# Redistribution of the sixteen single-tile top-k rounds of query tile 3 between the projection steps and the first half's attention slots

A Trainium2 kernel in raw Bass, reviewed for correctness before it was run.

## The reference

~~~python
import jax, jax.numpy as jnp
from jax import lax
import numpy as np
D_MODEL = 1024
BATCH = 1
SEQ = 1024
DEPTH = 2
N_HEADS_A = 8
HEAD_DIM = 64
WIDTH_A = N_HEADS_A * HEAD_DIM
N_IDX_HEADS = 8
IDX_DIM = 32
TOPK_MAX = 256
Q_BLOCK = 128
IDX_SCALE = (N_IDX_HEADS ** -0.5) * (IDX_DIM ** -0.5)
N_GROUPS_B = 8
GROUP_DIM_B = 64
WIDTH_B = N_GROUPS_B * GROUP_DIM_B
CHUNK = 128
IN_SPLITS = (WIDTH_A, HEAD_DIM, HEAD_DIM, N_IDX_HEADS * IDX_DIM, IDX_DIM, N_IDX_HEADS, WIDTH_B, WIDTH_B)
IN_WIDTH = WIDTH_A + 2 * HEAD_DIM + N_IDX_HEADS * IDX_DIM + IDX_DIM + N_IDX_HEADS + 2 * WIDTH_B
CONV_WIDTH = 31
D_FF = 4 * D_MODEL
ROPE_THETA = 10000.0
EPS = 1e-6
N_EVEN = (DEPTH + 1) // 2
N_ODD = DEPTH // 2
kernel_name = "hybrid_dsa_gmlp_conformer_block"
def rms_norm(x, g):
    xf = x.astype(jnp.float32)
    y = xf * lax.rsqrt(jnp.mean(xf * xf, axis=-1, keepdims=True) + EPS)
    return (y * g.astype(jnp.float32)).astype(x.dtype)
def rope(x, positions):
    d = x.shape[-1]
    half = d // 2
    inv_freq = ROPE_THETA ** (-jnp.arange(half, dtype=jnp.float32) * 2.0 / d)
    ang = positions.astype(jnp.float32)[..., None] * inv_freq
    cos = jnp.cos(ang)[:, :, None, :]
    sin = jnp.sin(ang)[:, :, None, :]
    xf = x.astype(jnp.float32)
    x1, x2 = xf[..., :half], xf[..., half:]
    out = jnp.concatenate([x1 * cos - x2 * sin, x2 * cos + x1 * sin], axis=-1)
    return out.astype(x.dtype)
def split_columns(z, sizes):
    outs, start = [], 0
    for s in sizes:
        outs.append(z[..., start:start + s])
        start += s
    return outs
def dsa_attention(q, k, v, qi, ki, wi):
    B, S = q.shape[0], q.shape[1]
    topk = min(TOPK_MAX, S // 4)
    nb = S // Q_BLOCK
    key_pos = jnp.arange(S)
    ki32 = ki.astype(jnp.float32)
    def to_blocks(a):
        return a.reshape((B, nb, Q_BLOCK) + a.shape[2:]).swapaxes(0, 1)
    def block_fn(args):
        blk, qb, qib, wib = args
        t = blk * Q_BLOCK + jnp.arange(Q_BLOCK)
        causal = key_pos[None, :] <= t[:, None]
        logits = jnp.einsum('bqhe,bse->bqhs', qib.astype(jnp.float32), ki32)
        score = jnp.einsum('bqh,bqhs->bqs', wib.astype(jnp.float32), jax.nn.relu(logits))
        score = jnp.where(causal[None], score, -jnp.inf)
        _, idx = lax.top_k(score, topk)
        k_sel = jax.vmap(lambda kk, ii: kk[ii])(k, idx)
        v_sel = jax.vmap(lambda vv, ii: vv[ii])(v, idx)
        valid = idx <= t[None, :, None]
        att = jnp.einsum('bqhd,bqkd->bqhk', qb.astype(jnp.float32),
                         k_sel.astype(jnp.float32)) * (HEAD_DIM ** -0.5)
        att = jnp.where(valid[:, :, None, :], att, -jnp.inf)
        p = jax.nn.softmax(att, axis=-1)
        out = jnp.einsum('bqhk,bqkd->bqhd', p, v_sel.astype(jnp.float32))
        return out.astype(qb.dtype)
    out = lax.map(block_fn, (jnp.arange(nb), to_blocks(q), to_blocks(qi), to_blocks(wi)))
    return out.swapaxes(0, 1).reshape(B, S, -1)
def spatial_gating(uv, g_v, w_s, b_s):
    B, S = uv.shape[0], uv.shape[1]
    u, vv = uv[..., :WIDTH_B], uv[..., WIDTH_B:]
    vv = rms_norm(vv, g_v)
    vv = vv.reshape(B, S // CHUNK, CHUNK, N_GROUPS_B, GROUP_DIM_B)
    w = w_s * jnp.tril(jnp.ones((CHUNK, CHUNK), dtype=w_s.dtype))[None]
    sv = jnp.einsum('gij,bcjgd->bcigd', w, vv) + b_s.T[None, None, :, :, None]
    return u * sv.reshape(B, S, WIDTH_B)
def even_layer(x, positions, g_norm, w_in, g_q, g_k, g_kidx, g_vb, w_s, b_s, w_out):
    B, S, _ = x.shape
    h = rms_norm(x, g_norm)
    z = h @ w_in
    q, k, v, qi, ki, wi, u, vb = split_columns(z, IN_SPLITS)
    q = rope(rms_norm(q.reshape(B, S, N_HEADS_A, HEAD_DIM), g_q), positions)
    k = rope(rms_norm(k, g_k)[:, :, None, :], positions)[:, :, 0]
    qi = rope(qi.reshape(B, S, N_IDX_HEADS, IDX_DIM), positions)
    ki = rope(rms_norm(ki, g_kidx)[:, :, None, :], positions)[:, :, 0]
    wi = wi * IDX_SCALE
    a_out = dsa_attention(q, k, v, qi, ki, wi)
    b_out = spatial_gating(jax.nn.gelu(jnp.concatenate([u, vb], axis=-1)), g_vb, w_s, b_s)
    return x + jnp.concatenate([a_out, b_out], axis=-1) @ w_out
def odd_layer(x, g_norm, w_pw1, w_dw, b_dw, g_conv, w_pw2):
    h = rms_norm(x, g_norm)
    z = h @ w_pw1
    y = z[..., :D_MODEL] * jax.nn.sigmoid(z[..., D_MODEL:])
    y = lax.conv_general_dilated(
        y, w_dw[:, None, :].astype(y.dtype), window_strides=(1,),
        padding=[(CONV_WIDTH - 1, 0)], dimension_numbers=('NWC', 'WIO', 'NWC'),
        feature_group_count=D_MODEL) + b_dw
    y = jax.nn.silu(rms_norm(y, g_conv))
    return x + y @ w_pw2
def channel_mixer(x, g_norm, w1, w2):
    h = rms_norm(x, g_norm)
    return x + jnp.square(jax.nn.relu(h @ w1)) @ w2
def setup_inputs(seed: int = 0) -> dict:
    key = jax.random.key(seed)
    ks = jax.random.split(key, 24)
    f32 = jnp.float32
    nrm = lambda k, shape, scale: jax.random.normal(k, shape, f32) * scale
    gain = lambda k, shape: 1.0 + 0.05 * jax.random.normal(k, shape, f32)
    x = jax.random.normal(ks[0], (BATCH, SEQ, D_MODEL), f32)
    offs = jax.random.randint(ks[1], (BATCH, 1), 0, 1024, dtype=jnp.int32)
    positions = (offs + jnp.arange(SEQ, dtype=jnp.int32)[None, :]).astype(jnp.int32)
    return {
        "x": x,
        "positions": positions,
        "ev_g_norm": gain(ks[2], (N_EVEN, D_MODEL)),
        "ev_w_in": nrm(ks[3], (N_EVEN, D_MODEL, IN_WIDTH), D_MODEL ** -0.5),
        "ev_g_q": gain(ks[4], (N_EVEN, HEAD_DIM)),
        "ev_g_k": gain(ks[5], (N_EVEN, HEAD_DIM)),
        "ev_g_kidx": gain(ks[6], (N_EVEN, IDX_DIM)),
        "ev_g_vb": gain(ks[7], (N_EVEN, WIDTH_B)),
        "ev_w_s": nrm(ks[8], (N_EVEN, N_GROUPS_B, CHUNK, CHUNK), 0.5 * CHUNK ** -0.5),
        "ev_b_s": 1.0 + nrm(ks[9], (N_EVEN, N_GROUPS_B, CHUNK), 0.05),
        "ev_w_out": nrm(ks[10], (N_EVEN, WIDTH_A + WIDTH_B, D_MODEL), (WIDTH_A + WIDTH_B) ** -0.5),
        "od_g_norm": gain(ks[11], (N_ODD, D_MODEL)),
        "od_w_pw1": nrm(ks[12], (N_ODD, D_MODEL, 2 * D_MODEL), D_MODEL ** -0.5),
        "od_w_dw": nrm(ks[13], (N_ODD, CONV_WIDTH, D_MODEL), CONV_WIDTH ** -0.5),
        "od_b_dw": nrm(ks[14], (N_ODD, D_MODEL), 0.01),
        "od_g_conv": gain(ks[15], (N_ODD, D_MODEL)),
        "od_w_pw2": nrm(ks[16], (N_ODD, D_MODEL, D_MODEL), D_MODEL ** -0.5),
        "ff_g_norm": gain(ks[17], (DEPTH, D_MODEL)),
        "ff_w1": nrm(ks[18], (DEPTH, D_MODEL, D_FF), D_MODEL ** -0.5),
        "ff_w2": nrm(ks[19], (DEPTH, D_FF, D_MODEL), 0.5 * D_FF ** -0.5),
    }
def reference(x, positions, ev_g_norm, ev_w_in, ev_g_q, ev_g_k, ev_g_kidx, ev_g_vb,
              ev_w_s, ev_b_s, ev_w_out, od_g_norm, od_w_pw1, od_w_dw, od_b_dw,
              od_g_conv, od_w_pw2, ff_g_norm, ff_w1, ff_w2):
    for layer in range(DEPTH):
        i = layer // 2
        if layer % 2 == 0:
            x = even_layer(x, positions, ev_g_norm[i], ev_w_in[i], ev_g_q[i], ev_g_k[i],
                           ev_g_kidx[i], ev_g_vb[i], ev_w_s[i], ev_b_s[i], ev_w_out[i])
        else:
            x = odd_layer(x, od_g_norm[i], od_w_pw1[i], od_w_dw[i], od_b_dw[i],
                          od_g_conv[i], od_w_pw2[i])
        x = channel_mixer(x, ff_g_norm[layer], ff_w1[layer], ff_w2[layer])
    return x
_drawn_inputs = setup_inputs
def setup_inputs(seed=0):
    import zlib
    import numpy as np
    out = dict(_drawn_inputs(seed))
    spreads = {}
    factors = {'ev_g_q': 8.0,
     'ev_g_k': 8.0,
     'ev_g_kidx': 5.064,
     'ev_g_vb': 7.143,
     'od_b_dw': 6.855,
     'ev_b_s': 4.107,
     'od_g_norm': 3.249,
     'od_g_conv': 3.043}
    for name, (base, spread) in spreads.items():
        noise = np.random.default_rng([zlib.crc32(name.encode()), seed]).standard_normal(out[name].shape)
        drawn = base * np.exp(spread * noise) if base else spread * noise
        out[name] = __import__('jax').numpy.asarray(drawn.astype(out[name].dtype))
    for name, factor in factors.items():
        out[name] = (out[name] * factor).astype(out[name].dtype)
    return out
~~~

## The kernel before

This version passed the check below.

Parts that the change does not touch are left out, as marked.

~~~python
from contextlib import ExitStack
import numpy as np
import concourse.bass as bass
from concourse import mybir
ALU = mybir.AluOpType
ACT = mybir.ActivationFunctionType
F32 = mybir.dt.float32
F32R = mybir.dt.float32r
I32 = mybir.dt.int32
AX_X = mybir.AxisListType.X
P = 128
SEQ = 1024
D = 1024
KT = D // P
HALF = 512
HT = HALF // P
HEADS, HD = 8, 64
IH, ID = 8, 32
TOPK = 256
ROUNDS = TOPK // 8
GROUPS, GD = 8, 64
IDX_SCALE = (IH ** -0.5) * (ID ** -0.5)
CONV = 31
EPS = 1e-6
K0, QI0, WI0, V0 = 0, 96, 352, 360
KH = HD // 2 + ID // 2
C0 = 424
CHUNK_COLS = [C0, 512, 512, 512]
KV, QC, UC, VC = range(4)
ORDER = ((KV, QC, UC, VC), (KV, UC, VC, QC))
NSTEP = 32
NEG = -1e30
TAKEN = -3e38
G_EV, G_FF0, G_OD, G_CONV, G_FF1, B_DW = range(6)
ZB = 16
WOUT, FF0, PW1, PW2, FF1 = ZB, ZB + 8, ZB + 72, ZB + 88, ZB + 96
EARLY = (2, 3, 6, 7)
SOLO = 2
NBLOCK = ZB + 160
STAGES = [("wout", 0, WOUT, 8), ("ff0", 0, FF0, 64), ("wout", 1, WOUT, 8), ("pw1", 0, PW1, 16),
          ("ff0", 1, FF0, 64), ("pw1", 1, PW1, 16),
          ("pw2", 0, PW2, 8), ("ff1", 0, FF1, 16 * SOLO), ("pw2", 1, PW2, 8), ("ff1", 1, FF1, 16 * SOLO)]
FIRST = {}
_n = 0
for _name, _half, _block, _count in STAGES:
    FIRST[_name, _half] = _n
    _n += _count
NUNIT = _n
AHEAD = 3
NORM_AT, Q_AT = (3, 2), 6
CAT_AT = ((2, 5), (1, 4))
LAST_CAT_AT = 7
def cats_at(half, a):
    t, h = a // 8, a % 8
    found = [(t - 1, g) for g in range(2) if h == CAT_AT[half][g] and t % 4]
    if h == LAST_CAT_AT and t % 4 == 3:
        found.append((t, 0))
    return found
IN_FLIGHT = (4, 2)
KEYS_TURN = {(5, 3): 0, (6, 1): 1, (6, 7): 2, (7, 6): 3, (19, 1): 4, (20, 1): 5, (21, 1): 6, (22, 1): 7}
QI_TURN = {(7, 2): 2, (8, 6): 3, (20, 7): 4, (24, 0): 5}
LOGIT_PLAN = {8: 4, 9: 4, 10: 4, 11: 4, **{at: 3 for at in range(21, 31)}, 31: 2}
LATE = 6
QI_LATE = {25: 6, 27: 7}
TOPK_PLAN = {11: 1, 12: 1, 13: 1, 14: 1, 15: 1, 18: 1, 24: 1, 25: 1}
TOPK_BESIDE = (12, 13, 14, 15, 20, 21, 22, 23)
LEFT_OUT = P // 8
assert sum(TOPK_PLAN.values()) + len(TOPK_BESIDE) == LEFT_OUT
TOPK_ALONE = (26, 26, 27, 27, 28, 29, 30)
TOPK_HEADS = (16, 18, 21)
STEPS_01 = 2 * (LEFT_OUT + ROUNDS)
X_SQUARES = {9: (0, 1), 10: (2, 3, 4), 11: (5, 6, 7)}
SPATIAL_AT = {(14, -1): 0, (15, -1): 1, (16, -1): 2, (19, -1): 3, (26, 0): 4, (27, 2): 5, (28, 2): 6, (29, -1): 7}
Q_FIRST = (29, -1)
SLOTS_AT = {(29, 2): 0, (29, 5): 1, (30, 0): 2, (30, 3): 3, (30, 6): 4, (31, 0): 5, (31, 3): 6, (31, 6): 7}
QI_ROTATE = {4: 2, 6: 3, 19: 4, 20: 5, 27: 6, 28: 7}
Q_ROTATE = {8: 0, 11: 1, 29: 2, 31: 3}
LOGIT_TILES = [(t, h, c0, min(c0 + HALF, P * (t + 1))) for t in range(2, 8) for h in range(IH)
               for c0 in range(0, P * (t + 1), HALF)]
def chunk_of(s):
    return ORDER[s // 16][s // 4 % 4]
def processed(s):
    return {3: 4, 4: 3}.get(s, s)
def step_of(c, t):
    return 16 * (t // 4) + 4 * ORDER[t // 4].index(c) + t % 4
def turned_at(half, a):
    if a in (32, 33, 34) and half:
        return 32 if a == 32 else None
    b = a - 2 if half else a - 1 if a <= HEADS else a - 3
    first = 32 * half if half or a <= HEADS else HEADS
    return b if first <= b < 32 * half + 32 else None
def summed_at(half, a):
    if a in (34, 35) and half:
        return 32 if a == 34 else None
    b = a - 3 if half else a - 2 if a <= HEADS + 1 else a - 4
    first = 32 * half if half or a <= HEADS + 1 else HEADS
    return b if first <= b < 32 * half + 32 else None
def slots_of(half):
    return range(32 * half, 32 * half + 36 - half)
def units_behind(s):
    return {0: (s + 4, s + 5), 1: (s + 5,), 2: (s + 5,), 3: ()}[s % 4] if 4 <= s < NSTEP - 4 else ()
def events(s):
    plan = LOGIT_PLAN.get(s, 0)
    first = sum(n for at, n in LOGIT_PLAN.items() if at < s)
    found = [(k, 0, "k", t) for (at, k), t in KEYS_TURN.items() if at == s]
    found += [(k, 1, "qi", t) for (at, k), t in QI_TURN.items() if at == s]
    found += [(KT - 1 - (plan - 1 - n) * KT // plan - 2 * (s == NSTEP - 1), 2, "logit", first + n) for n in range(plan)]
    found += [(k, 3, "first_queries", 0) for at, k in (Q_FIRST,) if at == s]
    found += [(k, 4, "slot", a) for (at, k), a in SLOTS_AT.items() if at == s]
    return sorted(found, key=lambda e: e[:2])
TOPK_BEFORE = {sum(IH * ((t + 4) // 4) for t in range(2, 6)) - back: n for back, n in {6: 2, 5: 1, 3: 1, 2: 1, 1: 1}.items()}
assert len(TOPK_ALONE) + sum(TOPK_BEFORE.values()) + len(TOPK_HEADS) == ROUNDS - LEFT_OUT
def late_logits(m):
    return range(LOGITS[LATE] + 4 * m, LOGITS[LATE] + 4 * m + 4)
def transposition_groups():
    groups = []
    for s in range(NSTEP):
        for _, _, kind, t in events(s):
            if kind in ("k", "qi"):
                groups += [(kind, t, g) for g in range(1 + (kind == "qi"))]
    for half in range(2):
        groups += [("q", 4 * half, 0), ("q", 4 * half, 1)]
        for a in slots_of(half):
            t, h = a // 8, a % 8
            if a < 32 * half + 32:
                groups += [("cat", *c) for c in cats_at(half, a)]
                if h == Q_AT and t % 4 < 3:
                    groups += [("q", t + 1, 0), ("q", t + 1, 1)]
                if a in QI_LATE:
                    groups += [("qi", QI_LATE[a], 0), ("qi", QI_LATE[a], 1)]
            b = turned_at(half, a)
            if b is not None:
                groups += [("p", b, g) for g in range((b // 8 + 4) // 4)]
        groups += [("cat", 4 * half + 3, 1)]
    return {key: n for n, key in enumerate(groups)}
TR = transposition_groups()
CATS = [n for key, n in TR.items() if key[0] == "cat"]
LOGITS = [0, 0, 0]
for _t in range(2, 8):
    LOGITS.append(LOGITS[-1] + IH * ((_t + 4) // 4))
UPS = {("ff0", 0): 0, ("ff0", 1): 32, ("ff1", 0): 64, ("ff1", 1): 64 + 8 * SOLO}
HIDDEN = 64 + 16 * SOLO
def chunks_of(stage):
    return range(SOLO if stage == "ff1" else 4)
PAIRED = range(SOLO, 4)
TERMS = 7
A11, A12, S1, S2, S3, A22, S4 = range(TERMS)
STAGE_STEPS = 4 * TERMS
PAIRED_STAGES = 2 * len(PAIRED)
PAIRED_STEPS = PAIRED_STAGES * STAGE_STEPS
READS = {A11: ((0, 0),), A12: ((0, 1),), S1: ((1, 0), (1, 1)), S2: ((0, 0),), S3: ((0, 0), (1, 0)), A22: ((1, 1),),
         S4: ((0, 1),)}
W_SUMS = (S1, S2, S3, S4)
B_SUMS = (S1, S2, S3, A22)
STARTS = (A11, A12, S1)
COPIED = (A11, S1, S2, A22)
W_AHEAD = 6
def term_of(g):
    return g // 4 % TERMS
W_LOADS = [(m, FF1 + 16 * PAIRED[2 * m // STAGE_STEPS // 2] + 8 * (2 * m // STAGE_STEPS % 2) + 2 * m % 4 + 4 * lower, late)
           for m in range(PAIRED_STEPS // 2) for lower, late in READS[term_of(2 * m)]]
W_SLOTS = 4
def loads_of(m):
    return [n for n, load in enumerate(W_LOADS) if load[0] == m]
def w_sums_through(m):
    return sum(term_of(2 * at) in W_SUMS for at in range(m + 1))
def b_sums_through(v):
    return 2 * sum(at % TERMS in B_SUMS for at in range(v + 1))
def copied(g):
    return g // STAGE_STEPS % 2 == 0 and term_of(g) in COPIED
def reads_through(g, by_copy):
    return sum(copied(at) == by_copy for at in range(g + 1))
SQUARE_AT = {(A12, 0): 4 * S1 + 3, (A12, 1): 4 * S2 + 3, (S3, 0): 4 * A22, (S3, 1): 4 * A22 + 2,
             (A22, 0): 4 * S4, (A22, 1): 4 * S4 + 2, (S4, 0): 4 * S4 + 3, (S4, 1): 4 * TERMS + 1}
SQUARES = sorted(SQUARE_AT, key=SQUARE_AT.get)
CONV_IN = {("ff0", 1): "conv0", ("ff1", 0): "conv1"}
CONSTS = 3
CONSTS_IN = 16 * 4
CREDIT = 2
CONV_BANK = 4
ON_POOL = {2: CONV}
CONV_ORDER = ([(k, ct) for group in ((0, 1, 2), (3, 4, 5), (6, 7)) for k in range(CONV) for ct in group],
              [(k, ct) for group in ((0, 1), (3, 4), (5, 6, 7)) for k in range(CONV) for ct in group
               if k >= ON_POOL.get(ct, 0)])
BANK_OF_TILE = ((0, 1, 2, 0, 1, 2, 0, 1), (0, 1, 0, 2, 0, 1, 2, 0))
CONV_UNITS = 48
POOL_TAPS = [(k, ct) for ct in ON_POOL for k in range(1, ON_POOL[ct])]
def taps_before(half):
    return half * len(CONV_ORDER[0])
def tap_before_in_bank(half, n):
    bank = BANK_OF_TILE[half][CONV_ORDER[half][n][1]]
    same = [at for at in range(n) if BANK_OF_TILE[half][CONV_ORDER[half][at][1]] == bank]
    return same[-1] if same else None
PW1_TAPS = [0] * 4 + [4] * 4 + [6] * 8
PW2_TAPS = [4] * 8
FF1_TAPS = [6] * 16
FF1_TAPS += [min(6, max(0, len(CONV_ORDER[1]) - sum(PW1_TAPS + PW2_TAPS + FF1_TAPS) - 6 * at)) for at in range(16)]
PW2_FROM = sum(PW1_TAPS)
FF1_FROM = PW2_FROM + sum(PW2_TAPS)
PW1_POOL = [0] * 8 + [1] * 8
PW2_POOL = [0, 1] * 4
FF1_POOL = [0, 1] * 4 + [2] * 6 + [1] * 2
assert sum(PW1_POOL + PW2_POOL + FF1_POOL) == len(POOL_TAPS) and sum(PW1_POOL + PW2_POOL) < CONV - 1
SQUARED = (range(8), (0, 1, 3, 4, 2, 5, 6, 7))
SQUARED_AT = ([1] * 8, [0, 0, 1, 1, 1, 1, 2, 2])
def bank_of(s):
    return s % 4 if chunk_of(s) == KV else 0 if s >= NSTEP - 4 else s % 2
def user_of_bank_before(s):
    return max((p for p in range(s) if bank_of(p) == bank_of(s)), default=None)
def wait_apart(engine, sem, value, passed):
    engine.wait_ge(sem, value)
    engine.sem_inc(passed, 1)
def branch_rows(g):
    return slice(4 - 4 * g, 8 - 4 * g)
def flat(buf, part, k):
    return buf[:, k, :] if part is None else buf[:, part, k, :]
def build(nc, x_t, positions, inv_freq, weights, gains, g_head, g_vb, w_s, b_s, w_dw, out_t):
    with ExitStack() as ctx:
        base = (nc.sbuf_base + 31) // 32 * 32
        def put(name, at, shape, dt=F32):
            size = int(np.prod(shape[1:])) * 4
            return nc.alloc_sbuf_tensor_at(name, shape, dt, offset=base + at), at + size
        KB = 1024
        h_buf, _ = put("h_buf", 0, [P, 2, KT, HALF], F32R)
        hid_buf, _ = put("hid_buf", 32 * KB, [P, 2, KT, HALF], F32R)
        first_p, _ = put("first_p", 32 * KB, [P, 2, KT, HALF])
        w_buf, _ = put("w_buf", 64 * KB, [P, 2, KT, HALF], F32R)
        raw, _ = put("raw", 96 * KB, [P, 2, KT, P])
        xt0, _ = put("xt0", 104 * KB, [P, KT, HALF])
        xt1, _ = put("xt1", 120 * KB, [P, KT, HALF])
        xt = [xt0, xt1]
        zt, a = put("zt", 104 * KB, [P, 4, V0])
        qz, a = put("qz", a, [P, HALF])
        tmp, a = put("tmp", a, [P, 2, HALF])
        pool_tmp, a = put("pool_tmp", a, [P, HALF])
        junk, a = put("junk", a, [P, HD + ID])
        inv_f, at_pos = put("inv_f", a, [P, KH])
        pos_i, _ = put("pos_i", at_pos, [P, 8], I32)
        k_stack, a = put("k_stack", a, [P, 4, HD], F32R)
        ki_stack, a = put("ki_stack", a, [P, 3, ID], F32R)
        odd_stacks = []
        for half in range(2):
            odd_k, at_ki = put(f"odd_k_stack{half}", 126 * KB + half * 8 * KB, [P, 4, HD], F32R)
            odd_ki, _ = put(f"odd_ki_stack{half}", at_ki, [P, 3, ID], F32R)
            odd_stacks.append((odd_k, odd_ki))
        bs, a = put("bs", a, [P, GROUPS])
        far, a = put("far", a, [P, P])
        pool_var, a = put("pool_var", a, [P, 16])
        assert a <= 120 * KB
        q_tok, _ = put("q_tok", 120 * KB, [P, 8, HEADS, HD])
        x_in, _ = put("x_in", 120 * KB, [P, KT, HALF])
        s_buf, a = put("s_buf", 0, [P, 2, SEQ])
        p_buf, a = put("p_buf", a, [P, 2, SEQ])
        pt_buf, a = put("pt_buf", a, [P, 2, SEQ])
        q_t0, a = put("q_t0", a, [P, HEADS, P], F32R)
        q_stack, a = put("q_stack", a, [P, HEADS, 2, HD], F32R)
        assert a <= 32 * KB
        k_t, a = put("k_t", 136 * KB, [P, SEQ], F32R)
        k_lo_t, a = put("k_lo_t", a, [P, SEQ], F32R)
        v_tok, a = put("v_tok", a, [P, 8, HD])
        score, late_stack = [None, None], []
        for t in range(2, 8):
            if t >= LATE:
                late_stack.append(put(f"late_stack{t}", a, [P, IH, 3, ID], F32R)[0])
            s, a = put(f"score{t}", a, [P, P * (t + 1)])
            score.append(s)
        late_stack.reverse()
        early, _ = put("early", a, [P, 2, KT, P])
        qi_t6, _ = put("qi_t6", a, [P, IH, P], F32R)
        qi_t7, _ = put("qi_t7", 120 * KB, [P, IH, P], F32R)
        late_tmp, _ = put("late_tmp", 124 * KB, [P, 2, HALF])
        b_tok, a = put("b_tok", a, [P, 8, HALF])
        y_buf, c = put("y_buf", 136 * KB, [P, KT, CONV - 1 + HALF])
        c_buf, c = put("c_buf", c, [P, KT, HALF])
        u_ring, c = put("u_ring", c, [P, 2, HALF])
        v_ring, c = put("v_ring", c, [P, 2, HALF])
        assert c <= a
        ident, a = put("ident", a, [P, P])
        ones, a = put("ones", a, [P, P])
        tri, a = put("tri", a, [P, P])
        gain, a = put("gain", a, [P, 6, KT])
        gh, at_half = put("gh", a, [P, HD + 2 * KH])
        minus_half, end_half = put("minus_half", at_half, [P, HEADS])
        wdw, a = put("wdw", a, [P, KT, CONV])
        assert end_half <= a
        small, a = put("small", a, [P, 176])
        at_sums = a
        sq_ring, a = put("sq_ring", a, [P, 2, HALF])
        sq_lo, _ = put("sq_lo", a, [P, HALF], F32R)
        sq_sum, a = put("sq_sum", a, [P, HALF])
        again = a
        qi_t0, a = put("qi_t0", again, [P, IH, P], F32R)
        qi_t1, _ = put("qi_t1", at_sums, [P, IH, P], F32R)
        qi_t = [None, None, qi_t0, qi_t1, qi_t0, qi_t1, qi_t6, qi_t7]
        qi_stack, a = put("qi_stack", a, [P, IH, 3, ID], F32R)
        ws, a = put("ws", a, [P, GROUPS, P])
        rope_tables, a = put("rope_tables", a, [P, 2, 8, KH])
        sin, cos = rope_tables[:, 0], rope_tables[:, 1]
        ki_t, a = put("ki_t", a, [P, SEQ], F32R)
        late_rope, _ = put("late_rope", a, [P, HALF])
        gvb, a = put("gvb", a, [P, HALF])
        end_z = a
        a_tok0, _ = put("a_tok0", again, [P, HALF])
        rms_bc, a = put("rms_bc", again, [P, HALF])
        tri_up, _ = put("tri_up", a, [P, P])
        root, _ = put("root", a, [P, HALF])
        sum_hi, a = put("sum_hi", a, [P, HALF], F32R)
        at_t_ring = a
        t_ring, a = put("t_ring", a, [P, 2, HALF])
        mask2, _ = put("mask2", a, [P, 3 * P])
        s_ring, a = put("s_ring", a, [P, 2, HALF])
# ... lines 312 to 329 left out
        x_kept = nc.dram_tensor("x_kept", (P, KT, HALF), F32)
        def yflat(k, at):
            return y_buf[:, k, bass.ds(at, HALF)]
        def scaled_tap(n):
            return (tap_early if n < sum(PW1_POOL) else u_ring)[:, n % 2]
        def gflat(g, k):
            return gain[:, g, bass.ds(k, 1)]
        psum = nc.alloc_psum_tensor("psum", [P, 8, HALF], F32)
# ... lines 338 to 353 left out
        def sem(name):
            return ctx.enter_context(nc.semaphore(name))
# ... lines 356 to 444 left out
        PREPS = ["z0", "z1", "ff0_0", "pw1_0", "ff0_1", "pw1_1", "ff1_0", "ff1_1"]
        PREP = {name: n for n, name in enumerate(PREPS)}
        STATS = ["z0", "z1", "ff0_0", "pw1_0", "ff0_1", "conv0", "pw1_1", "ff1_0", "conv1", "ff1_1"]
        STAT = {name: n for n, name in enumerate(STATS)}
        MEANS = [s for s in STATS if s[0] != "z"]
        MEAN = {name: n for n, name in enumerate(MEANS)}
        OPERAND = {("ff0", 0): (h_buf, hid_buf), ("pw1", 0): (h_buf, None), ("ff0", 1): (hid_buf, h_buf),
# ... lines 452 to 924 left out
        def _(pool):
# ... lines 926 to 949 left out
            T = nc.gpsimd.tensor_tensor
# ... lines 951 to 962 left out
            def index_queries(s, t):
# ... lines 964 to 967 left out
                qi_stack = stack_of_queries(t)
                q = zt[:, t % 4, QI0:WI0].rearrange("p (n d) -> p n d", n=IH)
                rope(q, t, IH, ID)
                nc.gpsimd.tensor_copy(qi_stack[:, :, 2, :], q)
                link(nc.gpsimd.tensor_copy(qi_stack[:, :, 0, :], q))
# ... lines 973 to 1042 left out
            def units(first, count, job=None, last=False, taps=None, taps_from=0):
                def group(i):
                    for r in range(4):
# ... lines 1046 to 1049 left out
                        if taps:
                            add_taps(taps_from + sum(taps[:4 * i + r]), taps[4 * i + r])
                if taps:
                    for i in range(count // 4):
# ... lines 1054 to 1059 left out
            def mlp(stage, half, hidden):
                first, ups = FIRST[stage, half], UPS[stage, half]
                for q in chunks_of(stage):
# ... lines 1063 to 1068 left out
                    if q == 0 and (stage, half) == ("ff1", 0):
                        done = sum(PW1_POOL + PW2_POOL)
                        units(first, 8, hidden_lo, taps=FF1_POOL[:8], taps_from=done)
                        units(first + 8, 8, taps=FF1_POOL[8:], taps_from=done + sum(FF1_POOL[:8]))
                        continue
                    units(first + 16 * q, 8, hidden_lo)
# ... lines 1075 to 1086 left out
            for name, half, _, count in STAGES:
# ... lines 1088 to 1118 left out
                else:
                    units(first, 8, taps=PW2_POOL if (name, half) == ("pw2", 0) else None, taps_from=sum(PW1_POOL))
        @block.scalar
        def _(act):
# ... lines 1123 to 1324 left out
            def scale_taps(first, count):
                for n in range(first, first + count):
# ... lines 1327 to 1331 left out
                    if n >= 2:
                        act.wait_ge(conv_pool, n - 1)
                    if n == sum(PW1_POOL):
                        act.wait_ge(act_silu, CREDIT + KT)
                    nc.scalar.activation(scaled_tap(n), yflat(ct, k), ACT.Copy, scale=wdw[:, ct, k:k + 1]
                                         ).then_inc(conv_scaled, 1)
            def units(first, count, job=None, last=False, unrolled=False, taps=None, taps_from=0):
                def group(i):
                    for r in range(4):
# ... lines 1341 to 1345 left out
                        if taps:
                            scale_taps(taps_from + sum(taps[:4 * i + r]), taps[4 * i + r])
                if first == 0 or taps or unrolled:
                    for i in range(count // 4):
# ... lines 1350 to 1386 left out
            def conv_squares(half):
# ... lines 1388 to 1392 left out
                def late_job(i, r):
                    done = sum(SQUARED_AT[1][:4 * i + r])
                    for n in range(done, done + SQUARED_AT[1][4 * i + r]):
                        ct = SQUARED[1][n]
# ... lines 1397 to 1403 left out
            def mlp(stage, half, hidden, following):
                first, ups = FIRST[stage, half], UPS[stage, half]
                for q in chunks_of(stage):
# ... lines 1407 to 1418 left out
                    if q == 0 and (stage, half) == ("ff1", 0):
                        done = sum(PW1_POOL + PW2_POOL)
                        units(first, 8, hidden_hi, taps=FF1_POOL[:8], taps_from=done)
                        units(first + 8, 8, taps=FF1_POOL[8:], taps_from=done + sum(FF1_POOL[:8]))
                        continue
                    if q == 3 and (stage, half) == ("ff0", 1):
# ... lines 1425 to 1439 left out
            for name, half, _, count in STAGES:
# ... lines 1441 to 1459 left out
                elif name == "pw2":
                    prepare = final(first, half, f"ff1_{half}", G_FF1, OPERAND[name, half][1])
                    units(first, 8, both(prepare, keep_second if half else None), taps=None if half else PW2_POOL,
                          taps_from=sum(PW1_POOL))
                elif name == "pw1":
                    def gate(part):
# ... lines 1466 to 1519 left out
            def square_hidden(n, term, z):
# ... lines 1521 to 1525 left out
                else:
                    act.wait_ge(product_read, reads_through(g + 1, False))
                    relus = sum(t != A22 for t, _ in SQUARES[:SQUARES.index((term, z)) + 1])
                    nc.scalar.activation(x, x, ACT.Relu).then_inc(pair_relu, 1)
                    act.wait_ge(pair_relu, 6 * (n // 2) + relus)
# ... lines 1531 to 1536 left out
            for g in range(PAIRED_STEPS):
# ... lines 1538 to 1544 left out
                for n in range(0, PAIRED_STAGES, 2):
                    for (term, z), at in SQUARE_AT.items():
                        if n * STAGE_STEPS + at == g:
                            square_hidden(n, term, z)
        @block.vector
        def _(dve):
            V = nc.vector
# ... lines 1552 to 1627 left out
            TWO_PI = 2 * np.pi
# ... lines 1629 to 1631 left out
            MAGIC = 1.5 * 2 ** 23
# ... lines 1633 to 1648 left out
            def process_keys(s, t, n):
                dve.wait_ge(z_read, s + 1)
                z = zt[:, t % 4]
                V.tensor_scalar(w_idx[t % 4], z[:, WI0:WI0 + IH], -IDX_SCALE if t == 2 else IDX_SCALE, None, ALU.mult)
                x, g = (a.rearrange("p (a d) -> p a d", a=2) for a in (z[:, K0:QI0], gh[:, HD:HD + 2 * KH]))
                dve.wait_ge(r_up, n + 1)
# ... lines 1655 to 1695 left out
            def index_scores(n):
# ... lines 1697 to 1699 left out
                sums = psum[:, 6:8, :].rearrange("p b n -> p (b n)") if t >= LATE else scores
                dst, src, w = (scores if h == IH - 1 else sums)[:, c0:c1], relu_of(n)[:, 0:c1 - c0], w_idx[t % 4][:, h:h + 1]
                if h == 0:
                    ins = V.tensor_scalar(dst, src, w, None, ALU.mult)
# ... lines 1704 to 1765 left out
            def attention_slot(a, half=0):
# ... lines 1767 to 1785 left out
                if h == Q_AT - 3 and t % 4 < 3:
                    split_queries(t + 1)
                if a in TOPK_HEADS:
                    topk((3,), next_alone())
                if h == 7 and t % 4 < 3:
# ... lines 1791 to 1793 left out
            for s in range(NSTEP):
# ... lines 1795 to 1802 left out
                for _, _, kind, n in events(s):
                    if kind == "logit":
                        for _ in range(TOPK_BEFORE.get(n, 0)):
                            topk((3,), next_alone())
                    if kind in ("logit", "slot"):
# ... lines 1808 to 1811 left out
                if s in TOPK_BESIDE:
                    beside = topk_in_parts((2, 3), 4 * rounds)
                    rounds += 1
                alone = TOPK_ALONE.count(s)
                if alone and c == VC:
                    beside = topk_in_parts((3,), next_alone())
# ... lines 1818 to 1899 left out
            def conv_squares(half):
                def job(i, r):
                    done = sum(SQUARED_AT[half][:4 * i + r])
                    for at in range(done, done + SQUARED_AT[half][4 * i + r]):
                        n = 8 * half + at
# ... lines 1905 to 1955 left out
            def mlp(stage, half, following):
# ... lines 1957 to 1968 left out
                for q in chunks_of(stage):
# ... lines 1970 to 1983 left out
                    if late and q == 0:
                        for r in range(16):
                            if r < 8:
                                relu_scaled(r // 4, r % 4)
                            else:
                                add_residual(down, half)((r - 8) // 4, r % 4)
                            done = FF1_FROM + sum(FF1_TAPS[:r])
                            convolve(1, done, done + FF1_TAPS[r])
                        continue
# ... lines 1993 to 2005 left out
                    if late:
                        squares = conv_squares(1)
                        for r in range(8):
                            relu_scaled(r // 4, r % 4)
                            done = FF1_FROM + sum(FF1_TAPS[:16 + r])
                            convolve(1, done, done + FF1_TAPS[16 + r])
                            squares(r // 4, r % 4)
# ... lines 2013 to 2051 left out
            for name, half, _, count in STAGES:
# ... lines 2053 to 2075 left out
                elif name == "pw2":
# ... lines 2077 to 2082 left out
                    for m in range(8):
                        done = PW2_FROM + sum(PW2_TAPS[:m])
                        residual(m // 4, m % 4)
                        convolve(1, done, done + PW2_TAPS[m] // 2)
                        prepare(m // 4, m % 4)
                        convolve(1, done + PW2_TAPS[m] // 2, done + PW2_TAPS[m])
                elif name == "pw1":
# ... lines 2090 to 2098 left out
                    if half:
                        dve.wait_ge(hid_lo, CREDIT + 64)
                        swish, scale = swish_arg(0), (scale_pair(0), scale_pair(1))
                        for m in range(16):
# ... lines 2103 to 2105 left out
                            if m == 8:
                                first_tap(2)
                            done = sum(PW1_TAPS[:m])
                            convolve(1, done, done + PW1_TAPS[m])
                    else:
# ... lines 2111 to 2165 left out
def kernel(**inputs):
# ... lines 2167 to 2173 left out
    q, kvi, u, v = (w_in[:, 0:512], w_in[:, 512:936], w_in[:, 936:1448], w_in[:, 1448:1960])
    k, v_a, qi, ki, wi = np.split(kvi, np.cumsum([HD, HD, IH * ID, ID]), axis=1)
    kvi = np.concatenate([k[:, :HD // 2], ki[:, :ID // 2], k[:, HD // 2:], ki[:, ID // 2:], qi, wi, v_a,
                          np.zeros((D, 512 - C0), w_in.dtype)], axis=1)
# ... lines 2178 to 2204 left out
    }
    arrays = {name: np.ascontiguousarray(a) for name, a in arrays.items()}
    nc = bacc.Bacc("TRN2", target_bir_lowering=False, num_devices=1,
                   dynamic_dma_scratch_size=1024)
    args = [nc.dram_tensor(name, a.shape, mybir.dt.from_np(a.dtype), kind="ExternalInput").ap()
            for name, a in arrays.items()]
    out_t = nc.dram_tensor("out_t", (KT, P, SEQ), F32, kind="ExternalOutput").ap()
    build(nc, *args, out_t)
# ... lines 2213 to 2215 left out
~~~

## The change

Query tile 3 needs 32 rounds of eight maxima. Sixteen run jointly with tile 2, and the other sixteen are placed wherever the Vector engine has spare time. The change takes the three rounds that sat inside attention slots 16, 18 and 21 and runs them earlier: one more in each of projection steps 26 and 27, and one more before the fourth-last index-logit tile of the step loop. The attention slots of the first half then carry no selection work, while the total and the order of the rounds stay the same.

~~~diff
--- before.py
+++ after.py
@@ -65,10 +65,10 @@
 TOPK_PLAN = {11: 1, 12: 1, 13: 1, 14: 1, 15: 1, 18: 1, 24: 1, 25: 1}
 TOPK_BESIDE = (12, 13, 14, 15, 20, 21, 22, 23)
 LEFT_OUT = P // 8
 assert sum(TOPK_PLAN.values()) + len(TOPK_BESIDE) == LEFT_OUT
-TOPK_ALONE = (26, 26, 27, 27, 28, 29, 30)
-TOPK_HEADS = (16, 18, 21)
+TOPK_ALONE = (26, 26, 26, 27, 27, 27, 28, 29, 30)
+TOPK_HEADS = ()
 STEPS_01 = 2 * (LEFT_OUT + ROUNDS)
 X_SQUARES = {9: (0, 1), 10: (2, 3, 4), 11: (5, 6, 7)}
 SPATIAL_AT = {(14, -1): 0, (15, -1): 1, (16, -1): 2, (19, -1): 3, (26, 0): 4, (27, 2): 5, (28, 2): 6, (29, -1): 7}
 Q_FIRST = (29, -1)
@@ -107,9 +107,9 @@
     found += [(KT - 1 - (plan - 1 - n) * KT // plan - 2 * (s == NSTEP - 1), 2, "logit", first + n) for n in range(plan)]
     found += [(k, 3, "first_queries", 0) for at, k in (Q_FIRST,) if at == s]
     found += [(k, 4, "slot", a) for (at, k), a in SLOTS_AT.items() if at == s]
     return sorted(found, key=lambda e: e[:2])
-TOPK_BEFORE = {sum(IH * ((t + 4) // 4) for t in range(2, 6)) - back: n for back, n in {6: 2, 5: 1, 3: 1, 2: 1, 1: 1}.items()}
+TOPK_BEFORE = {sum(IH * ((t + 4) // 4) for t in range(2, 6)) - back: n for back, n in {6: 2, 5: 1, 4: 1, 3: 1, 2: 1, 1: 1}.items()}
 assert len(TOPK_ALONE) + sum(TOPK_BEFORE.values()) + len(TOPK_HEADS) == ROUNDS - LEFT_OUT
 def late_logits(m):
     return range(LOGITS[LATE] + 4 * m, LOGITS[LATE] + 4 * m + 4)
 def transposition_groups():
~~~

## The check

The check is the build for the chip, then a run in the instruction-level simulator with its race detector on. The run must end, and the outputs must be finite and agree with the reference within bounds. The ways it can end:

A. it passes
B. a data race: two accesses to the same memory (SBUF, PSUM or DRAM) that nothing orders, a PSUM bank conflict among them
C. a semaphore race: a wait that different increments can meet, or an increment or clear that is not ordered with a wait and can change what the wait sees
D. deadlock or hang: instructions wait on each other for ever, whether the build finds the cycle, the simulator stops, or the run times out
E. NaN or inf turns up in an output or on the way
F. wrong values: finite, but they differ from the reference by more than the check allows
G. a read of memory that was never written or still holds another tile's data, or an access out of bounds
H. the build refuses the kernel: no space, an operand or instruction that the hardware rules do not allow, or a check of the builder such as low-precision accumulation
I. the chip stops the program with an error

## The review, before the run

**Counts.** `ROUNDS - LEFT_OUT` is 32 - 16 = 16. Before, the split was 7 alone, 6 before logits and 3 in heads. After, it is 9 + 7 + 0 = 16, so the assert holds. In semaphore steps, the joint rounds give 16 × 4 = 64 (`topk_in_parts((2, 3), 4 * rounds)`). The single rounds give 16 × 2 = 32. The sum is 96 = `STEPS_01`, so any wait for the end of tile 3 still sees its value, provided every planned round is emitted.

**Where the rounds land.**
- `LOGIT_PLAN` puts logits 0–15 in steps 8–11. Steps 21–30 take three each from 16, and step 31 takes 46 and 47.
- The base of `TOPK_BEFORE` is 8 + 8 + 16 + 16 = 48, so its keys are 42 to 47.
- Key 42 falls in step 29, keys 43, 44 and 45 in step 30, and keys 46 and 47 in step 31.
- The new key 44 is distinct and names a real logit event at k = 5 of step 30, so no round is lost.

**Joint before single.** The last joint round is in step 25 (`TOPK_PLAN`; `TOPK_BESIDE` ends at 23). The first single round is in step 26. Steps 26 and 27 contain no `TOPK_BEFORE` key, so no event round can cut into the `beside` generator there. `next_alone()` is called in program order at every site.

**Input ready.** Tile 3's scores come from logits 8–15 in steps 10 and 11. Tile 3 has been under selection since then, so the moved rounds touch the same score buffer and no new one.

**Consumer.** Tile 3's attention starts at slot 24. Its mask is most plausibly made at the `if h == 7 and t % 4 < 3` site of slot 23, whose body is not shown. The last round moves from slot 21 to before logit 47, so the producer is only further ahead of that consumer.

**Incidental ordering removed.** The Trainium skill's page "VectorE: DVE Perf Modes" says that program order on this engine does not make a read-after-write safe. The waits inside a removed `topk` could therefore have covered neighbouring accesses in slots 16, 18 and 21. Those slots run generic code, however. Slots 8 and 24 match 16 in head, 10 and 26 match 18, and 13 and 29 match 21. All of these ran without a round before and passed.

**Deadlock.** The rounds are Vector work on tile 3's scores, which are long finished, so the visible structure suggests no new wait on another engine. Delaying the Vector engine in steps 26, 27 and 30 delays its consumers but closes no cycle. Removing rounds from the slots only advances it.

**Cross-engine proxies.** An engine elsewhere could use the selection semaphore reaching `STEPS_01` as evidence that slot 21 has been passed. That value is now reached before the slots. No such wait is visible.

**Memory, shapes, numerics.** No allocation, operand, dtype or access pattern changes. The 32 rounds on tile 3 happen in the same sequence on the same data, so the selected set is identical. `a in TOPK_HEADS` with an empty tuple is valid Python and is simply false.

**Least trusted place.** `alone = TOPK_ALONE.count(s)` now gives 3 at steps 26 and 27, where it gave at most 2. `chunk_of(26)` and `chunk_of(27)` are both `VC`, so one round goes to `beside` and two remain. The code that emits the remainder is not shown. A loop over the remainder is correct. A plain `if` would emit one, losing two rounds in all and leaving the count at 92 instead of 96, so a wait for 96 would hang. The use of `.count(s)` points to a general loop, and steps 28–30 exercise the case with no `beside`.

Chances: A 85%, B 4%, C 1%, D 5%, E 0.5%, F 3%, G 0.5%, H 0.5%, I 0.5%.

Forecast: A

## The result

The version passed the check. It also gave the right result on a Trainium2 chip.

## An earlier try

An earlier version of this change deadlocked:

~~~text
DeadlockException: Deadlock detected!
simulate(): machine quiescent with 6 timeline(s) still parked — deadlock:
  core 0 I-12395: parked on SemWait { wait: SyncWait { sync_type: semaphore, id: 135, ant_name: Some("z_read"), wait_mode: sem_ge_imm, wait_value: Some(26), wait_reg: None }, receive_overhead_ns: 8 }
  core 0 I-14848: parked on SemWait { wait: SyncWait { sync_type: semaphore, id: 144, ant_name: Some("logit_used"), wait_mode: sem_ge_imm, wait_value: Some(29), wait_reg: None }, receive_overhead_ns: 8 }
  core 0 I-14851: parked on DeviceAcquire { device: Engine { engine: Activation, component: WAIT_STAGE }, role: OTHER, parts: DeviceParts { mask: 65535, mode: 0 } }
  core 0 I-1771: parked on SemWait { wait: SyncWait { sync_type: semaphore, id: 136, ant_name: Some("z_proc"), wait_mode: sem_ge_imm, wait_value: Some(25), wait_reg: None }, receive_overhead_ns: 12 }
  core 0 I-19373: parked on SemWait { wait: SyncWait { sync_type: semaphore, id: 163, ant_name: Some("topk_step"), wait_mode: sem_ge_imm, wait_value: Some(64), wait_reg: None }, receive_overhead_ns: 11 }
[cut]
~~~

From that version to this one:

~~~diff
--- before.py
+++ after.py
@@ -60,19 +60,19 @@
 KEYS_TURN = {(5, 3): 0, (6, 1): 1, (6, 7): 2, (7, 6): 3, (19, 1): 4, (20, 1): 5, (21, 1): 6, (22, 1): 7}
 QI_TURN = {(7, 2): 2, (8, 6): 3, (20, 7): 4, (24, 0): 5}
 LOGIT_PLAN = {8: 4, 9: 4, 10: 4, 11: 4, **{at: 3 for at in range(21, 31)}, 31: 2}
 LATE = 6
 QI_LATE = {25: 6, 27: 7}
 TOPK_PLAN = {11: 1, 12: 1, 13: 1, 14: 1, 15: 1, 18: 1, 24: 1, 25: 1}
 TOPK_BESIDE = (12, 13, 14, 15, 20, 21, 22, 23)
 LEFT_OUT = P // 8
 assert sum(TOPK_PLAN.values()) + len(TOPK_BESIDE) == LEFT_OUT
-TOPK_ALONE = (24, 25, 26, 26, 27, 27, 28, 29, 30)
+TOPK_ALONE = (26, 26, 26, 27, 27, 27, 28, 29, 30)
 TOPK_HEADS = ()
 STEPS_01 = 2 * (LEFT_OUT + ROUNDS)
 X_SQUARES = {9: (0, 1), 10: (2, 3, 4), 11: (5, 6, 7)}
 SPATIAL_AT = {(14, -1): 0, (15, -1): 1, (16, -1): 2, (19, -1): 3, (26, 0): 4, (27, 2): 5, (28, 2): 6, (29, -1): 7}
 Q_FIRST = (29, -1)
 SLOTS_AT = {(29, 2): 0, (29, 5): 1, (30, 0): 2, (30, 3): 3, (30, 6): 4, (31, 0): 5, (31, 3): 6, (31, 6): 7}
 QI_ROTATE = {4: 2, 6: 3, 19: 4, 20: 5, 27: 6, 28: 7}
 Q_ROTATE = {8: 0, 11: 1, 29: 2, 31: 3}
 LOGIT_TILES = [(t, h, c0, min(c0 + HALF, P * (t + 1))) for t in range(2, 8) for h in range(IH)
~~~

## Which parts matter

Each of these was run through the same check:

- the change without its part at lines 69 to 70 (from `TOPK_ALONE = (26, 26, 27, 27, 28, 29, 30)`) of the kernel before: was refused by the build ("AssertionError:  /   line 112, in <module>: assert len(TOPK_ALONE) + sum(TOPK_BEFORE.values()) + len(TOPK_HEADS) == ROUNDS - LEFT_OUT")
- the change without its part at lines 111 to 111 (from `TOPK_BEFORE = {sum(IH * ((t + 4) // 4) for t in range(2, 6)) - back: n`) of the kernel before: was refused by the build ("AssertionError:  /   line 112, in <module>: assert len(TOPK_ALONE) + sum(TOPK_BEFORE.values()) + len(TOPK_HEADS) == ROUNDS - LEFT_OUT")

## Why

**The order of the rounds decides.** Tile 3 shares 16 rounds with tile 2, at 4 semaphore steps each by `topk_in_parts((2, 3), 4 * rounds)`, so the joint rounds end at step value 64.
- Before step 24, `TOPK_PLAN` has given 6 joint rounds (11–15 and 18) and `TOPK_BESIDE` 8. That is 14 rounds, or 56.
- Step 24 brings the count to 60 and step 25 to 64.
- The new `TOPK_ALONE = (26, 26, 26, 27, 27, 27, 28, 29, 30)` starts at step 26, after all of them. The first `TOPK_BEFORE` key, 42, lies in step 29.

So when the first round on tile 3 alone is issued, every increment up to 64 comes from code that stands earlier.

**The earlier try shows the slip.** It differs in one line only, with `TOPK_ALONE = (24, 25, 26, 26, 27, 27, 28, 29, 30)`. Steps 24–27 are `VC`, so a single round went into `beside` at step 24. The simulator parked I-19373 on `topk_step` at 64.

In code order the waiter stands in step 24. At most 60 can be reached by the end of that step, wherever in it the planned joint round is emitted. The holder is the joint round of step 25, later in the Vector engine's own program. The engine waits for an increment that it issues only after the wait.

Two of the other printed waits fit a Vector engine stopped in step 24:
- - `z_proc` at 25 matches `spatial(4)`, which `SPATIAL_AT` places at `(26, 0)`, in step 26. It needs the Vector engine's work of step 24, which is `step_of(VC, 4)`.
- `logit_used` at 29 needs logit 28, the first logit of step 25.

The printed part of the log names no engine for I-19373. That it belongs to the Vector engine is inferred from its high number, the order of the blocks and these counts.

**The total.** `assert len(TOPK_ALONE) + sum(TOPK_BEFORE.values()) + len(TOPK_HEADS) == ROUNDS - LEFT_OUT` now reads 9 + 7 + 0 = 16. Without the part at lines 69 to 70 it reads 7 + 7 + 3 = 17. Without the part at line 111 it reads 9 + 6 + 0 = 15. Both were refused by the build, so the two parts must come together. The assert checks only the sum: the earlier try also gave 16 and then deadlocked.

**The new logit key.** Back 4 from 48 is key 44. Step 30 holds logits 43, 44 and 45, so `TOPK_BEFORE.get(n, 0)` meets it in the step loop. A back of 0 would give key 48. The loop's logits end at 47, so that loop would never issue the round although the assert would pass (not run).

**Three rounds in one step.** `alone = TOPK_ALONE.count(s)` is now 3 at steps 26 and 27. One round goes to `beside`, which leaves two. A branch that issued only one of these would drop two rounds in all, which should show as a hang or a wrong selection (not run). The pass indicates that both are issued, although the lines are left out.

**Empty attention slots.** `if a in TOPK_HEADS` is false for every slot. The pass, with the race detector on, found no race or hang in slots 16, 18 and 21 once the waits of the removed rounds were gone.

**Not settled.** No timing is shown, so whether the move saves time is open. No run isolates key 44 or the triple count.

## On a chip

The result states that this version also gave the right output on a Trainium2 chip, so its values do not rest on the simulator alone. The Trainium skill's page "VectorE: DVE Perf Modes" says that program order on that engine does not make a read-after-write safe, so moved rounds rely on real waits; one correct chip run agrees with those waits being enough but does not prove it for every timing. No chip timing is shown.

## The review in hindsight

The forecast of A was right. The deciding step was "The last joint round is in step 25 (`TOPK_PLAN`; `TOPK_BESIDE` ends at 23). The first single round is in step 26." That is exactly the condition the earlier try broke. The count 9 + 7 + 0 = 16 and the placing of key 44 in step 30 were also correct and needed.

There is one real flaw. The paragraph on joint before single did not say why that order is needed; the one hazard it named was an event round that might "cut into the `beside` generator". The deadlock paragraph considered a "new wait on another engine" and delayed consumers, not a wait of the Vector engine on itself. The nearest deadlock was the Vector engine waiting on its own later increments. The review had already computed 16 × 4 = 64 joint steps. Counting them by step (56 before step 24, 60 after it, 64 after step 25) would have shown that a single round at step 24 that waits for 64 hangs, that one at step 25 depends on whether it stands before or after that step's joint round, and that from step 26 on all 64 increments stand earlier.

The place named as least trusted, three rounds in one step, was a fair doubt about code left out, and the pass closes it.

## What to carry to other kernels

When rounds of a semaphore-counted sequence are moved in a static schedule, tabulate the count reached at each step and check every moved round's wait against increments that stand earlier in the same engine's program. An engine can deadlock on itself: here a single round at step 24 needed 64 where at most 60 had been issued. An assert on the total number of rounds can catch a half-made change, as it did here, but not a wrong order, since the deadlocked try had the same total of 16.
